# Access to the gain columns in the constant tile and to the scatter matrix's fp32 form in the expert combine

A Trainium2 kernel in raw Bass, reviewed for correctness before it was run.

## The reference

~~~python
import math
import jax, jax.numpy as jnp
from jax import lax
import numpy as np
D_MODEL = 1024
BATCH = 1
SEQ = 256
DEPTH = 2
MLA_HEADS = 8
MLA_Q_LORA = 512
MLA_KV_LORA = 256
MLA_NOPE = 128
MLA_ROPE = 64
MLA_V = 128
ROPE_THETA = 10000.0
DIFF_HEADS = 8
DIFF_HEAD_DIM = 64
D_FF_DENSE = 2816
N_EXPERTS = 8
TOP_K = 2
D_FF_EXPERT = 3584
Q_BLOCK = 128
EPS = 1e-6
N_DENSE = (DEPTH + 1) // 2
N_MOE = DEPTH // 2
W_CQ = MLA_Q_LORA
W_CKV = MLA_KV_LORA
W_KR = MLA_ROPE
W_DQ = DIFF_HEADS * 2 * DIFF_HEAD_DIM
W_DK = DIFF_HEADS * 2 * DIFF_HEAD_DIM
W_DV = DIFF_HEADS * 2 * DIFF_HEAD_DIM
D_IN = W_CQ + W_CKV + W_KR + W_DQ + W_DK + W_DV
MLA_OUT = MLA_HEADS * MLA_V
DIFF_OUT = DIFF_HEADS * 2 * DIFF_HEAD_DIM
kernel_name = "hybrid_mla_diffattn_gated_moe_encoder"
def rms_norm(x, gain):
    xf = x.astype(jnp.float32)
    y = xf * lax.rsqrt(jnp.mean(xf * xf, axis=-1, keepdims=True) + EPS)
    return (y * gain.astype(jnp.float32)).astype(x.dtype)
def apply_rope(x, pos):
    half = x.shape[-1] // 2
    inv_freq = ROPE_THETA ** (-jnp.arange(half, dtype=jnp.float32) / half)
    ang = pos.astype(jnp.float32)[..., None] * inv_freq
    ang = ang.reshape(ang.shape[:2] + (1,) * (x.ndim - 3) + (half,))
    cos, sin = jnp.cos(ang), jnp.sin(ang)
    xf = x.astype(jnp.float32)
    x1, x2 = xf[..., :half], xf[..., half:]
    return jnp.concatenate([x1 * cos - x2 * sin, x2 * cos + x1 * sin], axis=-1).astype(x.dtype)
def alibi_slopes():
    return 2.0 ** (-8.0 * jnp.arange(1, DIFF_HEADS + 1, dtype=jnp.float32) / DIFF_HEADS)
def to_blocks(a):
    b, s = a.shape[:2]
    a = a.reshape((b, s // Q_BLOCK, Q_BLOCK) + a.shape[2:])
    return jnp.moveaxis(a, 1, 0)
def from_blocks(a):
    a = jnp.moveaxis(a, 0, 1)
    return a.reshape((a.shape[0], a.shape[1] * a.shape[2]) + a.shape[3:])
def mla_attention(c_q, c_kv, k_rope, pos, q_norm_g, kv_norm_g, w_uq, w_ukv,
                  qn_nope_g, qn_rope_g, kn_nope_g, kn_rope_g):
    b, s, _ = c_q.shape
    q = (rms_norm(c_q, q_norm_g) @ w_uq).reshape(b, s, MLA_HEADS, MLA_NOPE + MLA_ROPE)
    kv = (rms_norm(c_kv, kv_norm_g) @ w_ukv).reshape(b, s, MLA_HEADS, MLA_NOPE + MLA_V)
    q_nope = rms_norm(q[..., :MLA_NOPE], qn_nope_g)
    q_rope = apply_rope(rms_norm(q[..., MLA_NOPE:], qn_rope_g), pos)
    k_nope = rms_norm(kv[..., :MLA_NOPE], kn_nope_g)
    v = kv[..., MLA_NOPE:]
    k_r = apply_rope(rms_norm(k_rope, kn_rope_g), pos)
    scale = (MLA_NOPE + MLA_ROPE) ** -0.5
    def block(args):
        qn, qr = args
        sc = (jnp.einsum('bqhn,bkhn->bhqk', qn, k_nope)
              + jnp.einsum('bqhr,bkr->bhqk', qr, k_r))
        p = jax.nn.softmax(sc.astype(jnp.float32) * scale, axis=-1).astype(v.dtype)
        return jnp.einsum('bhqk,bkhv->bqhv', p, v)
    o = from_blocks(lax.map(block, (to_blocks(q_nope), to_blocks(q_rope))))
    return o.reshape(b, s, MLA_OUT)
def diff_attention(q, k, v, pos, qn_g, kn_g, lam_q1, lam_k1, lam_q2, lam_k2,
                   subln_g, lambda_init):
    b, s, _ = q.shape
    q = rms_norm(q.reshape(b, s, DIFF_HEADS, 2, DIFF_HEAD_DIM), qn_g)
    k = rms_norm(k.reshape(b, s, DIFF_HEADS, 2, DIFF_HEAD_DIM), kn_g)
    v = v.reshape(b, s, DIFF_HEADS, 2 * DIFF_HEAD_DIM)
    lam = (jnp.exp(jnp.sum(lam_q1.astype(jnp.float32) * lam_k1.astype(jnp.float32)))
           - jnp.exp(jnp.sum(lam_q2.astype(jnp.float32) * lam_k2.astype(jnp.float32)))
           + lambda_init)
    slopes = alibi_slopes()
    pos_f = pos.astype(jnp.float32)
    scale = DIFF_HEAD_DIM ** -0.5
    def block(args):
        qb, pq = args
        sc = jnp.einsum('bqhcd,bkhcd->bhcqk', qb, k).astype(jnp.float32) * scale
        dist = jnp.abs(pq[:, :, None] - pos_f[:, None, :])
        sc = sc - slopes[None, :, None, None, None] * dist[:, None, None]
        p = jax.nn.softmax(sc, axis=-1)
        w = (p[:, :, 0] - lam * p[:, :, 1]).astype(v.dtype)
        return jnp.einsum('bhqk,bkhv->bqhv', w, v)
    o = from_blocks(lax.map(block, (to_blocks(q), to_blocks(pos_f))))
    o = rms_norm(o, subln_g) * (1.0 - lambda_init)
    return o.reshape(b, s, DIFF_OUT)
def swiglu(h, w_gate, w_up, w_down):
    return (jax.nn.silu(h @ w_gate) * (h @ w_up)) @ w_down
def moe_swiglu(h, w_router, w_gate_e, w_up_e, w_down_e):
    b, s, d = h.shape
    t = h.reshape(b * s, d)
    logits = (t @ w_router).astype(jnp.float32)
    top_vals, top_idx = lax.top_k(logits, TOP_K)
    top_w = jax.nn.softmax(top_vals, axis=-1)
    combine = jnp.sum(jax.nn.one_hot(top_idx, N_EXPERTS, dtype=jnp.float32)
                      * top_w[..., None], axis=1).astype(t.dtype)
    out = jnp.zeros_like(t)
    for e in range(N_EXPERTS):
        y = swiglu(t, w_gate_e[e], w_up_e[e], w_down_e[e])
        out = out + combine[:, e:e + 1] * y
    return out.reshape(b, s, d)
def setup_inputs(seed: int = 0) -> dict:
    key = jax.random.key(seed)
    keys = iter(jax.random.split(key, 64))
    def w(shape, fan_in):
        return jax.random.normal(next(keys), shape, jnp.float32) * (fan_in ** -0.5)
    def gain(shape):
        return 1.0 + 0.02 * jax.random.normal(next(keys), shape, jnp.float32)
    def small(shape, std):
        return std * jax.random.normal(next(keys), shape, jnp.float32)
    L = DEPTH
    return {
        "x": jax.random.normal(next(keys), (BATCH, SEQ, D_MODEL), jnp.float32),
        "positions": jnp.broadcast_to(jnp.arange(SEQ, dtype=jnp.int32), (BATCH, SEQ)),
        "attn_norm_g": gain((L, D_MODEL)),
        "w_in": w((L, D_MODEL, D_IN), D_MODEL),
        "w_gate": w((L, D_MODEL, 2 * D_MODEL), D_MODEL),
        "mla_q_norm_g": gain((L, MLA_Q_LORA)),
        "mla_kv_norm_g": gain((L, MLA_KV_LORA)),
        "mla_w_uq": w((L, MLA_Q_LORA, MLA_HEADS * (MLA_NOPE + MLA_ROPE)), MLA_Q_LORA),
        "mla_w_ukv": w((L, MLA_KV_LORA, MLA_HEADS * (MLA_NOPE + MLA_V)), MLA_KV_LORA),
        "mla_qn_nope_g": gain((L, MLA_NOPE)),
        "mla_qn_rope_g": gain((L, MLA_ROPE)),
        "mla_kn_nope_g": gain((L, MLA_NOPE)),
        "mla_kn_rope_g": gain((L, MLA_ROPE)),
        "diff_qn_g": gain((L, DIFF_HEAD_DIM)),
        "diff_kn_g": gain((L, DIFF_HEAD_DIM)),
        "diff_lam_q1": small((L, DIFF_HEAD_DIM), 0.1),
        "diff_lam_k1": small((L, DIFF_HEAD_DIM), 0.1),
        "diff_lam_q2": small((L, DIFF_HEAD_DIM), 0.1),
        "diff_lam_k2": small((L, DIFF_HEAD_DIM), 0.1),
        "diff_subln_g": gain((L, 2 * DIFF_HEAD_DIM)),
        "w_branch_a": w((L, MLA_OUT, D_MODEL), MLA_OUT),
        "w_branch_b": w((L, DIFF_OUT, D_MODEL), DIFF_OUT),
        "w_out": w((L, D_MODEL, D_MODEL), D_MODEL),
        "ffn_norm_g": gain((L, D_MODEL)),
        "dense_w_gate": w((N_DENSE, D_MODEL, D_FF_DENSE), D_MODEL),
        "dense_w_up": w((N_DENSE, D_MODEL, D_FF_DENSE), D_MODEL),
        "dense_w_down": w((N_DENSE, D_FF_DENSE, D_MODEL), D_FF_DENSE),
        "moe_w_router": w((N_MOE, D_MODEL, N_EXPERTS), D_MODEL),
        "moe_w_gate": w((N_MOE, N_EXPERTS, D_MODEL, D_FF_EXPERT), D_MODEL),
        "moe_w_up": w((N_MOE, N_EXPERTS, D_MODEL, D_FF_EXPERT), D_MODEL),
        "moe_w_down": w((N_MOE, N_EXPERTS, D_FF_EXPERT, D_MODEL), D_FF_EXPERT),
    }
def reference(x, positions, attn_norm_g, w_in, w_gate, mla_q_norm_g, mla_kv_norm_g,
              mla_w_uq, mla_w_ukv, mla_qn_nope_g, mla_qn_rope_g, mla_kn_nope_g,
              mla_kn_rope_g, diff_qn_g, diff_kn_g, diff_lam_q1, diff_lam_k1,
              diff_lam_q2, diff_lam_k2, diff_subln_g, w_branch_a, w_branch_b, w_out,
              ffn_norm_g, dense_w_gate, dense_w_up, dense_w_down, moe_w_router,
              moe_w_gate, moe_w_up, moe_w_down):
    splits = [W_CQ, W_CQ + W_CKV, W_CQ + W_CKV + W_KR, W_CQ + W_CKV + W_KR + W_DQ,
              W_CQ + W_CKV + W_KR + W_DQ + W_DK]
    for layer in range(DEPTH):
        h = rms_norm(x, attn_norm_g[layer])
        c_q, c_kv, k_rope, dq, dk, dv = jnp.split(h @ w_in[layer], splits, axis=-1)
        o_a = mla_attention(c_q, c_kv, k_rope, positions,
                            mla_q_norm_g[layer], mla_kv_norm_g[layer],
                            mla_w_uq[layer], mla_w_ukv[layer],
                            mla_qn_nope_g[layer], mla_qn_rope_g[layer],
                            mla_kn_nope_g[layer], mla_kn_rope_g[layer])
        lambda_init = 0.8 - 0.6 * math.exp(-0.3 * layer)
        o_b = diff_attention(dq, dk, dv, positions, diff_qn_g[layer], diff_kn_g[layer],
                             diff_lam_q1[layer], diff_lam_k1[layer],
                             diff_lam_q2[layer], diff_lam_k2[layer],
                             diff_subln_g[layer], lambda_init)
        g_a, g_b = jnp.split(jax.nn.sigmoid(h @ w_gate[layer]), 2, axis=-1)
        merged = g_a * (o_a @ w_branch_a[layer]) + g_b * (o_b @ w_branch_b[layer])
        x = x + merged @ w_out[layer]
        h = rms_norm(x, ffn_norm_g[layer])
        j = layer // 2
        if layer % 2 == 0:
            x = x + swiglu(h, dense_w_gate[j], dense_w_up[j], dense_w_down[j])
        else:
            x = x + moe_swiglu(h, moe_w_router[j], moe_w_gate[j], moe_w_up[j], moe_w_down[j])
    return x
_drawn_inputs = setup_inputs
def setup_inputs(seed=0):
    import zlib
    import numpy as np
    out = dict(_drawn_inputs(seed))
    spreads = {}
    factors = {'mla_q_norm_g': 8.0,
     'mla_kv_norm_g': 8.0,
     'mla_qn_nope_g': 8.0,
     'mla_qn_rope_g': 8.0,
     'mla_kn_nope_g': 8.0,
     'mla_kn_rope_g': 4.492,
     'diff_qn_g': 2.972,
     'diff_subln_g': 3.701}
    for name, (base, spread) in spreads.items():
        noise = np.random.default_rng([zlib.crc32(name.encode()), seed]).standard_normal(out[name].shape)
        drawn = base * np.exp(spread * noise) if base else spread * noise
        out[name] = __import__('jax').numpy.asarray(drawn.astype(out[name].dtype))
    for name, factor in factors.items():
        out[name] = (out[name] * factor).astype(out[name].dtype)
    return out
~~~

## The kernel before

This version read memory that it had not written, or went out of bounds:

~~~text
RuntimeError: Attempt to read data for sbuf tensor gn_50 (id: 7) accessed memory that's potentially conflicting with
  - cst_49 (line 177, 
~~~

Parts that the change does not touch are left out, as marked.

~~~python
from contextlib import ExitStack
import numpy as np
import concourse.bass as bass
from concourse import mybir
F32 = mybir.dt.float32
F32R = mybir.dt.float32r
BF16 = mybir.dt.bfloat16
U32 = mybir.dt.uint32
I32 = mybir.dt.int32
ALU = mybir.AluOpType
ACT = mybir.ActivationFunctionType
AX = mybir.AxisListType
P = 128
T = 256
TT = T // P
D = 1024
DB = D // P
DEPTH = 2
HEADS = 8
QLB, KLB = 4, 2
ROPE = 64
HALF = ROPE // 2
EPS = 1e-6
MLA_SCALE = float((128 + 64) ** -0.5)
DIFF_SCALE = float(64 ** -0.5)
EXPERTS = 8
EXP_CHUNKS = 3584 // 512
CAP = P
MAX_ROUNDS = -(-T // CAP)
TWO_PI_HI, TWO_PI_MID = 6.28125, 0.0019350051879882812
TWO_PI_LO = float(2 * np.pi - 6.28125 - 0.0019350051879882812)
PI_IN = 3.1415925
ROUND = 12582912.0
LAMBDA_INIT = [0.8 - 0.6 * float(np.exp(-0.3 * l)) for l in range(DEPTH)]
# ... lines 35 to 40 left out
GAIN, GAIN_COLS = columns(("attn", DB), ("ffn", DB), ("q_lat", QLB), ("kv_lat", KLB), ("qn", 1), ("kn", 1),
                          ("dq", 1), ("dk", 1), ("sub", 1))
CONST, CONST_COLS = columns(("ident", P), ("gains", DEPTH * GAIN_COLS), ("slope", HEADS), ("inv_freq", HALF), ("rope_g", DEPTH * 2 * ROPE),
                            ("before", P), ("ones", P), ("slot_no", CAP), ("first_wins", EXPERTS), ("row_no", TT))
STAT, STAT_COLS = columns(("kv", TT), ("kr", TT), ("cq", TT), ("dq0", 16), ("dk0", 16), ("qr", 16), ("qn0", 8),
                          ("kn0", 8), ("kn1", 8), ("qn1", 8), ("dq1", 16), ("dk1", 16), ("ob", 16))
GROUP = dict(kv=256, kr=64, cq=512, dq0=64, dk0=64, qr=64, qn0=128, kn0=128, kn1=128, qn1=128, dq1=64, dk1=64, ob=128)
PIECES = dict(cq=(0, 3), kv=(1, 2), dq0=(4, 5), dk0=(6, 7), qr=(8,), v=(9,), qn0=(10,), kn=(11,),
              dv0=(12, 13), qn1=(14,), dq1=(15, 16), dv1=(17, 18), dk1=(19, 20), g0=(21, 22), g1=(23, 24), g2=(25, 26),
              g3=(27, 28), a0=(29, 30), a1=(31, 32), b0=(33, 34), b1=(35, 36), o=(37, 38, 39, 40))
ATT_PIECES = 41
FF_CHUNKS = 6
DENSE = [("g", 0, 0), ("g", 0, 1), ("u", 0, 0), ("u", 0, 1)]
# ... lines 54 to 56 left out
DENSE_AT = ATT_PIECES
ATT_AT = [0, ATT_PIECES + len(DENSE)]
PRE = 2 * ATT_PIECES + len(DENSE)
PIECE = 2048
KV_WIDTH = KLB * P + ROPE
RAW, HIGH = 6, 4
# ... lines 63 to 67 left out
SUMMED = ("dq0", "dk0", "qr", "qn0", "kn0", "kn1", "qn1", "dq1", "dk1")
SQUARED = ("kv", "cq", "dq0", "dk0", "qr", "qn0", "kn0", "kn1", "qn1", "dq1", "dk1")
SCALED = ("kv", "cq", "dq0", "dk0", "qn0", "kn0", "kn1", "qn1", "dq1", "dk1")
CHUNKS = ("kv", "cq", "dq0", "dk0", "qr", "qn0", "kn0", "kn1", "qn1", "dq1", "dk1")
OPERANDS = ("KR", "dq0a", "dq0b", "dk0a", "dk0b", "qn0a", "qn0b", "qra", "qrb", "kn0a", "kn0b", "kn1a", "kn1b",
            "qn1a", "qn1b", "dq1a", "dq1b", "dk1a", "dk1b")
FROM_LATENTS = ("qr", "qn0", "qn1", "kn0", "kn1")
VALUES = ("v0.0", "v0.1", "v1.0", "v1.1", "dv0.0", "dv0.1", "dv1.0", "dv1.1")
def nth(order, l, name):
    return l * len(order) + order.index(name) + 1
BANKS = ("proj0", "proj1", "proj2", "score0", "score1", "trans0", "trans1", "ctx")
# ... lines 79 to 99 left out
        for h in range(HEADS):
            put(l, f"score{h % 2}", f"S{h}")
        for d in range(HEADS):
            put(l, "score0", f"E{d}.0")
            put(l, "score1", f"E{d}.1")
        n = 2
        for name in ("qn1", "dq1", "dv1", "dk1", "g0", "g1", "g2", "g3", "a0"):
            for t in range(TT):
                put(l, f"proj{n % 3}", f"{name}.{t}")
                n += 1
        put(l, "proj2", "a1.0")
        put(l, "score0", "a1.1")
        put(l, "score1", "b0.0")
        put(l, "proj0", "b1.0")
        put(l, "proj1", "b1.1")
        put(l, "proj2", "o1.1")
        turned = ["KV", "cqa", "cqb", "KR", "dq0a", "dq0b", "dk0a", "dk0b", "qn0a", "qn0b", "qra", "qrb", "kn0a",
                  "kn0b", "kn1a", "kn1b"]
        for u in range(2 * HEADS):
            turned += [f"W{u}"] + {1: ["qn1a", "qn1b"], 3: ["dq1a", "dq1b"], 8: ["dk1a", "dk1b"]}.get(u, [])
        turned += ["ob0", "ob1", "ob2", "ob3", "m0", "m1", "m2", "m3"]
        for n, name in enumerate(turned):
            put(l, f"trans{n % 2}", name)
        put(l, "score0", "o0.0")
        put(l, "score1", "o0.1")
        turns(l, "f")
        if l % 2 == 0:
            n = 0
            for c in range(FF_CHUNKS):
                for m in "gu":
                    for t in range(TT):
                        put(l, f"proj{n % 3}", f"ff{m}{c}.{t}")
                        n += 1
                put(l, "trans0", *(f"h{c}.{j}" for j in range(2 if c < FF_CHUNKS - 1 else 1)))
            put(l, "score0", "acc0.0")
            put(l, "score1", "acc0.1")
            put(l, "trans1", "acc1.0")
            put(l, "ctx", "acc1.1")
        else:
            put(l, "trans1", "logit")
            put(l, "proj1", "warm")
            put(l, "proj2", "rank")
    return jobs, used
JOBS, MOE_START = bank_table()
GRAN = 2048
GRANS = EXPERTS * EXP_CHUNKS * 6
PER_EXPERT = EXP_CHUNKS * 6
WS, HS = 14, 6
EARLY = 3
def along(k, rnd, per_rnd, e=0, per_e=0):
    v = k
    for reg, per in ((rnd, per_rnd), (e, per_e)):
        v = v + reg * per if isinstance(reg, int) else reg * per + v
    return v
def first_round(rnd):
    return isinstance(rnd, int) and rnd == 0
def gran(k, rnd, e=0):
    return along(k, rnd, GRANS, e, PER_EXPERT)
def step_no(c, rnd, e=0):
    return along(c, rnd, EXPERTS * EXP_CHUNKS, e, EXP_CHUNKS)
def step_use(name, s, rnd, e=0):
    return step_no(MOE_START.get(name, 0) + s, rnd, e)
def first_gran(s):
    return 6 * s - 2 if s else 0
MOE_USES = dict(ctx=(9, 1), trans1=(9, 1), proj2=(10, 1), score0=(9, 1), score1=(8, 1))
COMBINED = ((("ctx", EXPERTS), ("trans1", EXPERTS)), (("score0", EXPERTS), ("proj2", EXPERTS + 1)))
STORED = EXPERTS - 1
ZERO_ROW = STORED * CAP
def bank_use(bank, k, rnd, e=0):
    per_rnd, per_e = MOE_USES[bank]
    return along(MOE_START[bank] + k, rnd, per_rnd, e, per_e)
SBUF_AT = 16512
def build(nc, x_rows, pos_row, pos_col, const, lam_vecs, w_pre, ffn_row, w_router, w_exp, out, h_rows, y_rows):
    with ExitStack() as ctx:
        def sem(name):
            return ctx.enter_context(nc.semaphore(name))
        def place(name, shape, at, dt=F32):
            return nc.alloc_sbuf_tensor_at(name, [P] + shape, dt, offset=at)
        top = [SBUF_AT]
        def keep(name, shape, dt=F32):
            t = place(name, shape, top[0], dt)
            n = 4
            for s in shape:
                n *= s
            top[0] += -(-n // 32) * 32
            return t
        cst = keep("cst", [CONST_COLS])
        gn = place("gn", [DEPTH, GAIN_COLS], SBUF_AT + 4 * CONST["gains"][0])
        lams = keep("lams", [DEPTH, 8])
        poscf = keep("poscf", [TT])
        marks = keep("marks", [8])
        eps = keep("eps", [1])
        mx, nmx, sums, rcp = (keep(n, [12]) for n in ("mx", "nmx", "sums", "rcp"))
        ss, ms, ry, rq = (keep(n, [STAT_COLS]) for n in ("ss", "ms", "ry", "rq"))
        ssx, msx, epsx, rsx, rqx = (keep(n, [2 * DEPTH, TT]) for n in ("ssx", "msx", "epsx", "rsx", "rqx"))
        rt = keep("rt", [6, TT, EXPERTS])
        sc1 = keep("sc1", [8, TT])
        back = keep("back", [5, 2, TT])
        back_at = keep("back_at", [2, TT], U32)
        cnt = keep("cnt", [EXPERTS + 8])
        nrnd = keep("nrnd", [1], I32)
        slots_of = keep("slots_of", [TT, EXPERTS + 2])
        wt = keep("wt", [TT, EXPERTS + 2])
        wr = keep("wr", [DB * EXPERTS])
        pair = keep("pair", [TT, 2])
        w_next, w_now = keep("w_next", [1]), keep("w_now", [1])
        idx = keep("idx", [1], U32)
        selb = keep("selb", [TT * EXPERTS], BF16)
        x_tok = keep("x_tok", [TT, D])
        raw_at = [top[0] + n * 4 * PIECE for n in range(RAW)]
        raw = [keep(f"raw{n}", [PIECE]) for n in range(RAW)]
        low = [place(f"raw{n}_r", [PIECE], raw_at[n], F32R) for n in range(RAW)]
        high = [keep(f"hi{n}", [PIECE], F32R) for n in range(HIGH)]
        base = top[0]
        K = 1024
        dqT = place("dqT", [HEADS, T], base)
        dkT = place("dkT", [HEADS, T], base + 8 * K)
        v_diff = place("v_diff", [TT, D], base + 16 * K)
        dprob = place("dprob", [2, 2, TT, T], base + 24 * K)
        sq = place("sq", [TT, 512], base + 24 * K)
        rop = place("rop", [2, 512], base + 28 * K)
        prob = place("prob", [2, TT, T], base + 28 * K)
        probT = place("probT", [2, TT, T], base + 32 * K)
        zb = place("zb", [2, TT, 512], base + 36 * K)
        merged = place("merged", [TT, D], base + 36 * K)
        qnT = place("qnT", [HEADS, T], base + 44 * K)
        knT = place("knT", [HEADS, T], base + 52 * K)
        gates = place("gates", [TT, 2 * D], base + 44 * K)
        qrT = place("qrT", [HEADS // 2, T], base + 60 * K)
        v_mla = place("v_mla", [TT, D], base + 64 * K)
        ob = place("ob", [TT, D], base + 64 * K)
        hT_hi, hT_lo = (place(n, [DB, T], base + at * K, F32R) for n, at in (("hT_hi", 72), ("hT_lo", 80)))
        obT_hi, obT_lo = (place(n, [DB, T], base + at * K, F32R) for n, at in (("obT_hi", 72), ("obT_lo", 80)))
        oaT_hi, oaT_lo = (place(n, [DB, T], base + at * K, F32R) for n, at in (("oaT_hi", 88), ("oaT_lo", 96)))
        mgT_hi, mgT_lo = (place(n, [DB, T], base + at * K, F32R) for n, at in (("mgT_hi", 88), ("mgT_lo", 96)))
        lat_hi, lat_lo = (place(n, [KLB + QLB, T], base + at * K, F32R) for n, at in (("lat_hi", 88), ("lat_lo", 96)))
        krT = place("krT", [T], base + 104 * K)
        blank = place("blank", [P], base + 104 * K)
        dist = place("dist", [TT, T], base + 105 * K)
        tabs = place("tabs", [2, 2, TT, ROPE], base + 107 * K)
        cs = place("cs", [2, TT, HALF], base + 109 * K)
        rspare = place("rspare", [512], base + 109 * K + 512)
        junk = place("junk", [D], base + 109 * K + 512, BF16)
        lamv = place("lamv", [DEPTH, 4, 64], base + 44 * K)
        posr = place("posr", [T], base + 46 * K, I32)
        posc = place("posc", [TT], base + 47 * K, I32)
        prow = place("prow", [T], base + 48 * K)
        negd = place("negd", [TT, T], base + 50 * K)
        ang, revs = (place(n, [TT, HALF], base + at * K) for n, at in (("ang", 52), ("revs", 53)))
        silu = place("silu", [TT, 512], base + 16 * K)
        hid = place("hid", [TT, 512], base + 20 * K)
        hidT = [place(n, [4, T], base + at * K, F32R) for n, at in (("dhT_hi", 24), ("dhT_lo", 28))]
        w_at = [base + n * 8 * K for n in range(4)] + [raw_at[1], raw_at[2], raw_at[3]] \
            + [base + (36 + n * 8) * K for n in range(4)] + [raw_at[4], raw_at[5], raw_at[0]]
        w_raw = [place(f"w_raw{n}", [GRAN], at)[:] for n, at in enumerate(w_at)]
        w_low = [place(f"w_raw{n}_r", [GRAN], at, F32R)[:] for n, at in enumerate(w_at)]
        w_hi = [high[(PRE + n) % HIGH] for n in range(HIGH)] + [place(f"hi{4 + n}", [GRAN], base + (68 + 8 * n) * K, F32R) for n in range(HS - HIGH)]
        hT32 = place("hT32", [DB, T], base + 68 * K)
        grow = place("grow", [D], base + 32 * K)
        y_sent = place("y_sent", [D], base + 32 * K)
        y_hi = place("y_hi", [D], base + 32 * K, F32R)
        he_hi, he_lo = (place(n, [DB, CAP], base + at * K, F32R) for n, at in (("he_hi", 84), ("he_lo", 88)))
        hidT_hi, hidT_lo = (place(n, [4, CAP], base + at * K, F32R) for n, at in (("hidT_hi", 92), ("hidT_lo", 94)))
        hidT_end = [place(n, [4, CAP], base + at * K, F32R) for n, at in (("hidT_end_hi", 84), ("hidT_end_lo", 86))]
        silu_e, hid_e = place("silu_e", [4 * P], base + 96 * K), place("hid_e", [4 * P], base + 98 * K)
        G = place("G", [TT, CAP], base + 100 * K)
        S = place("S", [T], base + 102 * K, F32R)
        S32 = place("S32", [T], base + 102 * K)
        htok = place("htok", [TT, D], base + 104 * K)
        ranks = place("ranks", [2, P], base + 76 * K, BF16)
        herow = place("herow", [D], base + 104 * K)
        y_lo = place("y_lo", [D], base + 108 * K, F32R)
        zeros = place("zeros", [D], base + 108 * K)
        junk_r = place("junk_r", [D], base + 84 * K, BF16)
        ps = {b: ctx.enter_context(nc.psum_tensor(f"ps_{b}", [P, 2 * T], F32)) for b in BANKS}
        full = {b: sem(f"{b}_full") for b in BANKS}
        free = {b: sem(f"{b}_free") for b in BANKS}
        piece_full = [sem(f"piece_full{n}") for n in range(RAW)]
        first_full = sem("first_full")
        first_hi = sem("first_hi")
        first_lo = sem("first_lo")
        piece_hi = sem("piece_hi")
        piece_lo = sem("piece_lo")
        hi_used = sem("hi_used")
        piece_used = sem("piece_used")
        ident_in = sem("ident_in")
        x_in = [sem(f"x_in{n}") for n in range(3)]
        const_in = sem("const_in")
        blank_set = sem("blank_set")
        pos_in = sem("pos_in")
        row_in = sem("row_in")
        eps_set = sem("eps_set")
        angle_ready = sem("angle_ready")
        sin_ready = sem("sin_ready")
        lam_dot = sem("lam_dot")
        lam_exp = sem("lam_exp")
        x_ready = sem("x_ready")
        xs_ready = sem("xs_ready")
        rsx_ready = sem("rsx_ready")
        h_hi_ready = sem("h_hi_ready")
        h_ready = sem("h_ready")
        sq_ready = sem("sq_ready")
        summed = sem("summed")
        squared = sem("squared")
        scaled = sem("scaled")
        rope_in = sem("rope_in")
        rotated_q = sem("rotated_q")
        kr_in = sem("kr_in")
        rotated_k = sem("rotated_k")
        lat_hi_ready = sem("lat_hi_ready")
        lat_ready = sem("lat_ready")
        operand = sem("operand")
        value = sem("value")
        mla_max = sem("mla_max")
        mla_exp = sem("mla_exp")
        mla_prob = sem("mla_prob")
        diff_max = sem("diff_max")
        diff_exp = sem("diff_exp")
        diff_prob = sem("diff_prob")
        probT_ready = sem("probT_ready")
        oa_hi_ready = sem("oa_hi_ready")
        oa_ready = sem("oa_ready")
        ob_copied = sem("ob_copied")
        ob_squared = sem("ob_squared")
        ob_scaled = sem("ob_scaled")
        ob_hi_ready = sem("ob_hi_ready")
        ob_ready = sem("ob_ready")
        gate_ready = sem("gate_ready")
        merged_ready = sem("merged_ready")
        mg_hi_ready = sem("mg_hi_ready")
        mg_ready = sem("mg_ready")
        ff_silu = sem("ff_silu")
        ff_hid = sem("ff_hid")
        ff_hi_ready = sem("ff_hi_ready")
        ff_ready = sem("ff_ready")
        router_act = sem("router_act")
        router_dve = sem("router_dve")
        silu_ready = sem("silu_ready")
        hid_ready = sem("hid_ready")
        route_exp_in = sem("route_exp_in")
        route_exp_out = sem("route_exp_out")
        sel_ready = sem("sel_ready")
        rounds_ready = sem("rounds_ready")
        gather_ready = sem("gather_ready")
        weights_ready = sem("weights_ready")
        rows_stored = sem("rows_stored")
        idx_ready = sem("idx_ready")
        herow_in = sem("herow_in")
        y_hi_ready = sem("y_hi_ready")
        zeros_set = sem("zeros_set")
        y_stored = sem("y_stored")
        back_ready = sem("back_ready")
        back_in = sem("back_in")
        back_added = sem("back_added")
        rows_gained = sem("rows_gained")
# ... lines 355 to 367 left out
        def c_(name):
            a, b = CONST[name]
            return cst[:, a:b]
        def g_(l, name, j=0):
            a = GAIN[name][0] + j
            return gn[:, l, a:a + 1]
        def blk(ap, b, n=P):
            return ap[:, b * n:(b + 1) * n]
# ... lines 376 to 396 left out
        def _(sp):
            a, b = CONST["ident"][0], CONST["gains"][1]
            sp.dma_start(cst[:, a:b], const[:, a:b]).then_inc(ident_in, 16)
            rows = x_rows.rearrange("(t p) d -> p t d", p=P)
            sp.dma_start(x_tok[:, :, 256:512], rows[:, :, 256:512]).then_inc(x_in[1], 16)
# ... lines 402 to 411 left out
            load(3)
            sp.dma_start(cst[:, b:], const[:, b:]).then_inc(const_in, 16)
            for dst, src in ((lamv[:], lam_vecs), (posr[:], pos_row), (posc[:], pos_col)):
                sp.dma_start(dst, src).then_inc(pos_in, 16)
# ... lines 416 to 453 left out
        def _(pe):
# ... lines 455 to 466 left out
            def open_(l, name):
                return take(*JOBS[l, name])
            def mm(o, lhsT, rhs, k, n):
                m = nc.tensor.matmul(o, lhsT, rhs, start=(k == 0), stop=(k == n - 1))
                if k < n - 1:
# ... lines 472 to 541 left out
            def attention(l):
# ... lines 543 to 573 left out
                def pair_scores(u):
# ... lines 575 to 578 left out
                    for v, o, _ in pair:
                        for q in range(TT):
                            mm(o[:, q * T:(q + 1) * T], qnT[:, v, q * P:(q + 1) * P], knT[:, v], q, 4)
                    for q in range(TT):
                        for v, o, r in pair:
                            m = mm(o[:, q * T:(q + 1) * T], qrT[r, v // 2, q * P:(q + 1) * P], krT[r, :], TT + q, 4)
                            if q == TT - 1:
                                m.then_inc(full[JOBS[l, f"S{v}"][0]], 1)
                def scores(u):
                    d = u - HEADS
                    pe.wait_ge(operand, nth(OPERANDS, l, f"dk{d // 4}b"))
                    for c in range(2):
# ... lines 591 to 593 left out
                        for q in range(TT):
                            m = mm(o[:, q * T:(q + 1) * T], dqT[r, d, q * P:(q + 1) * P], dkT[r, d], 0, 1)
                        m.then_inc(full[bank], 1)
                def turn_prob(u):
# ... lines 598 to 604 left out
                def weigh(u):
                    pe.wait_ge(probT_ready, l * 2 * HEADS + u + 1)
                    o = open_(l, f"C{u}")
                    if u < HEADS:
                        pe.wait_ge(value, nth(VALUES, l, f"v{u // 4}.1"))
                        for k in range(TT):
                            m = mm(o[:, 0:T], blk(v_mla[:, k], u), probT[:, u % 2, k], k, TT)
                    else:
                        d = u - HEADS
                        pe.wait_ge(value, nth(VALUES, l, f"dv{d // 4}.1"))
                        for q in range(TT):
                            for k in range(TT):
                                m = mm(o[:, q * P:(q + 1) * P], probT[:, u % 2, k, q * P:(q + 1) * P],
                                       blk(v_diff[:, k], d), k, TT)
                    m.then_inc(full["ctx"], 1)
# ... lines 620 to 776 left out
                    if c:
                        turn_hid(c - 1, 0)
                    in_("g", c, 1, 0)
                    in_("g", c, 1, 1)
                    if c:
                        turn_hid(c - 1, 1)
                    for part in range(2):
                        for t in range(TT):
                            in_("u", c, part, t)
                    if c:
                        down(c - 1, 0, (0, 1), (0, 1))
                        down(c - 1, 1, (0, 1), (0, 1))
                c = FF_CHUNKS - 1
                in_("g", c, 0, 0)
                turn_hid(c - 1, 0)
                in_("g", c, 0, 1)
                turn_hid(c - 1, 1)
                in_("u", c, 0, 0)
                in_("u", c, 0, 1)
                down(c - 1, 0, (0, 1), (0, 1))
                turn_hid(c, 0)
                down(c - 1, 1, (0,), (0, 1))
                down(c, 0, (0,), (0, 1))
                down(c - 1, 1, (1,), (0, 1))
                turn_x(l + 1, "x", 0)
                turn_x(l + 1, "x", 1)
                down(c, 0, (1,), (0, 1))
            def route(l):
                pe.wait_ge(row_in, 32)
                o = open_(l, "logit")
                for k in range(DB):
                    if k == DB // 2:
                        turn_x(l, "f", 2)
                        turn_x(l, "f", 3)
                    if k % 4 == 0:
                        pe.wait_ge(router_act, k // 4 + 1)
                    if k % 4 == 2:
                        pe.wait_ge(router_dve, k // 4 + 1)
                    for t in range(TT):
                        m = mm(o[:, t * EXPERTS:(t + 1) * EXPERTS], hT32[:, k, t * P:(t + 1) * P], blk(wr, k, EXPERTS),
                               k + t, DB + TT - 1)
                m.then_inc(full["trans1"], 1)
                settle()
                warm(l, "warm", 20)
                pe.wait_ge(sel_ready, 1)
                o = open_(l, "rank")
                E = EXPERTS
                mm(o[:, 0:E], ranks[:, 0], selb[:, 0:E], 0, 1)
                mm(o[:, E:2 * E], ranks[:, 0], selb[:, E:2 * E], 0, 2)
                mm(o[:, E:2 * E], ranks[:, 1], selb[:, 0:E], 1, 2)
                mm(o[:, 2 * E:4 * E], ranks[:, 1], selb[:, 0:2 * E], 0, 1).then_inc(full["proj2"], 1)
            def gather(bank_value):
                pe.wait_ge(rows_gained, 1)
                pe.wait_ge(gather_ready, 1)
                for half, bank in enumerate(("ctx", "trans1")):
                    o = take(bank, bank_value(bank))
                    for b in range(4):
                        for t in range(TT):
                            c = (half * 4 + b) * P
                            m = mm(o[:, b * CAP:(b + 1) * CAP], htok[:, t, c:c + P], G[:, t], t, TT)
                    m.then_inc(full[bank], 1)
            def turn_rows(number, bank_value):
                pe.wait_ge(herow_in, number)
                for half, bank in enumerate(("ctx", "trans1")):
                    o = take(bank, bank_value(bank))
                    for b in range(4):
                        c = (half * 4 + b) * P
                        m = nc.tensor.transpose(o[:, b * CAP:(b + 1) * CAP], herow[:, c:c + P], c_("ident"))
                    m.then_inc(full[bank], 1)
            def slot_columns(ready, value):
                pe.wait_ge(weights_ready, ready)
                o = take("proj2", value)
                for t in range(TT):
                    m = mm(o[:, 0:2], G[:, t], pair[:, t], t, TT)
                m.then_inc(full["proj2"], 1)
            def scatter_matrix(value):
                o = take("proj2", value)
                for t in range(TT):
                    m = nc.tensor.transpose(o[:, t * P:(t + 1) * P], G[:, t], c_("ident"))
                m.then_inc(full["proj2"], 1)
            def combine(t, half, bank, value):
                o = take(bank, value)
                c = slice(half * 512, (half + 1) * 512)
                if half == 0:
                    for n, y in enumerate((y_hi, y_lo)):
                        m = mm(o[:], S[:, t * P:(t + 1) * P], y[:, c], n, 2)
                else:
                    m = mm(o[:], S32[:, t * P:(t + 1) * P], y_sent[:, c], 0, 1)
                m.then_inc(full[bank], 1)
            def experts(rnd):
                def three(o, a_hi, a_lo, w_h, w_l, first, last):
                    m = nc.tensor.matmul(o, a_hi, w_h, start=first, stop=False)
                    if owed:
                        m.then_inc(owed.pop(0), 1)
                    nc.tensor.matmul(o, a_lo, w_h, start=False, stop=False)
                    return nc.tensor.matmul(o, a_hi, w_l, start=False, stop=last)
                def granule(k, e):
                    pe.wait_ge(gran_lo, gran(k + 1, rnd, e))
                    return w_hi[k % HS][:], w_low[k % WS]
                def project(m_, s, e):
                    o = take(f"proj{m_}", step_use(f"proj{m_}", s, rnd, e))
                    for half in range(2):
                        if m_ == 0 and s % EXP_CHUNKS == 0:
                            pe.wait_ge(he_ready, along(2 * (s // EXP_CHUNKS) + half + 1, rnd, 2 * EXPERTS, e, 2))
                        h, lo_ = granule(first_gran(s) + 2 * m_ + half, e)
                        for k in range(4):
                            kk = half * 4 + k
                            m = three(o[:], he_hi[:, kk], he_lo[:, kk], blk(h, k, 512), blk(lo_, k, 512),
                                      kk == 0, kk == DB - 1)
                        if half == 0:
                            m.then_inc(gran_done, 1)
                    m.then_inc(full[f"proj{m_}"], 1)
                    release(gran_done)
                def hid_parts(s, e):
                    return hidT_end if isinstance(e, int) and e and s == EXP_CHUNKS - 1 else (hidT_hi, hidT_lo)
                def turn(s, e):
                    pe.wait_ge(hid_ready, step_use("hid", s + 1, rnd, e))
                    o = take("trans0", step_use("trans0", s, rnd, e))
                    for f in range(4):
                        m = nc.tensor.transpose(o[:, f * CAP:(f + 1) * CAP], hid_e[:, f * P:(f + 1) * P], c_("ident"))
                        if owed and f < 3:
                            m.then_inc(owed.pop(0), 1)
                    m.then_inc(full["trans0"], 1)
                def down(s, k0, e):
                    c = s % EXP_CHUNKS
                    if c == 0:
                        for b in range(2):
                            take(f"score{b}", bank_use(f"score{b}", s // EXP_CHUNKS, rnd, e))
                    pe.wait_ge(hid_turned, step_no(s + 1, rnd, e))
                    x_h, x_l = hid_parts(s, e)
                    if isinstance(e, int) and e and c == EXP_CHUNKS - 1:
                        parts = [granule(k0 + half, e) for half in range(2)]
                        for b in range(2):
                            for f in range(4):
                                h, lo_ = parts[f // 2]
                                at_ = slice(f % 2 * D + b * 512, f % 2 * D + (b + 1) * 512)
                                m = three(ps[f"score{b}"][:], x_h[:, f], x_l[:, f], h[:, at_], lo_[:, at_],
                                          False, f == 3)
                                if b and f == 1:
                                    m.then_inc(gran_done, 1)
                            m.then_inc(full[f"score{b}"], 1)
                        release(gran_done)
                        return
                    for half in range(2):
                        h, lo_ = granule(k0 + half, e)
                        if half and isinstance(e, int) and e and s == EXP_CHUNKS - 2:
                            turn(s + 1, e)
                        order = [(k, b) for k in range(2) for b in range(2)]
                        if half and c == EXP_CHUNKS - 1:
                            order = [(k, b) for b in range(2) for k in range(2)]
                        for k, b in order:
                            f = half * 2 + k
                            at_ = slice(k * D + b * 512, k * D + (b + 1) * 512)
                            m = three(ps[f"score{b}"][:], x_h[:, f], x_l[:, f], h[:, at_], lo_[:, at_],
                                      c == 0 and f == 0, c == EXP_CHUNKS - 1 and f == 3)
                            if c == EXP_CHUNKS - 1 and f == 3:
                                m.then_inc(full[f"score{b}"], 1)
                        if half == 0 or c < EXP_CHUNKS - 1:
                            m.then_inc(gran_done, 1)
                        else:
                            release(gran_done)
                def step(s, e):
                    if s == 4 and not isinstance(e, int):
                        slot_columns(along(2, rnd, EXPERTS, e, 1), bank_use("proj2", 1, rnd, e))
                    project(0, s, e)
                    if s:
                        turn(s - 1, e)
                    project(1, s, e)
                    if s == EXP_CHUNKS - 1 and not isinstance(e, int):
                        turn_rows(along(16, rnd, 16 * EXPERTS, e, 16), lambda bank: bank_use(bank, 1, rnd, e))
                    if s:
                        down(s - 1, first_gran(s) + 4, e)
                def first_columns():
                    slot_columns(along(1, rnd, EXPERTS), bank_use("proj2", 0, rnd))
                if first_round(rnd):
# ... lines 952 to 995 left out
        def _(act):
# ... lines 997 to 1003 left out
            A = nc.scalar.activation
# ... lines 1005 to 1356 left out
            def experts(rnd):
# ... lines 1358 to 1372 left out
                def outputs(e):
                    act.wait_ge(y_stored, along(16, rnd, 16 * STORED, e, 16))
                    for b in range(2):
                        y = y_hi if isinstance(e, int) and b == 0 else y_sent
                        o = fresh(f"score{b}", bank_use(f"score{b}", 0, rnd, e))
                        A(y[:, b * 512:(b + 1) * 512], o[:], ACT.Identity, scale=w_now[:, 0:1]).then_inc(y_hi_ready, 1)
# ... lines 1379 to 1445 left out
        def _(dve):
            V = nc.vector
# ... lines 1448 to 1866 left out
            def route(l):
# ... lines 1868 to 1871 left out
                E = EXPERTS
# ... lines 1873 to 1891 left out
                gained(1).then_inc(rows_gained, 1)
                a, b = CONST["before"][0], CONST["ones"][1]
                V.tensor_copy(ranks[:].rearrange("p a b -> p (a b)"), cst[:, a:b])
                o = of(l, "logit")
                lg = o[:, 0:TT * E].rearrange("p (a b) -> p a b", a=TT)
# ... lines 1897 to 1934 left out
            def count_rounds(l):
                E = EXPERTS
# ... lines 1937 to 2132 left out
        def _(pool):
            G_ = nc.gpsimd
            def tables(l):
                a, _ = CONST["rope_g"]
                for which in range(2):
                    g1, g2 = (cst[:, a + (l * 2 + which) * ROPE + n * HALF:a + (l * 2 + which) * ROPE + (n + 1) * HALF]
                              .unsqueeze(1).broadcast_to((P, TT, HALF)) for n in range(2))
                    cos, sin = cs[:, 0], cs[:, 1]
# ... lines 2141 to 2201 left out
            def store_rows(rnd, e):
                pool.wait_ge(y_hi_ready, along(2 * e + 2, rnd, 2 * EXPERTS))
                pool.dma_start(y_rows[e * CAP:(e + 1) * CAP, :], y_sent[:]).then_inc(y_stored, 16)
            def fetch_back(rnd):
                pool.wait_ge(back_ready, along(1, rnd, 1))
# ... lines 2207 to 2226 left out
            with pool.If(n > 1):
                with pool.Fori(1, n) as rnd:
# ... lines 2229 to 2233 left out
                    fetch_back(rnd)
def constants(f, gains):
    c = np.zeros((P, CONST_COLS), np.float32)
    def put(name, a):
        c[:, CONST[name][0]:CONST[name][1]] = a
    p = np.arange(P)
    put("ident", np.eye(P))
    put("gains", gains.reshape(P, -1))
    put("ones", 1.0)
    put("before", p[:, None] < p[None, :])
# ... lines 2244 to 2251 left out
def layout(a):
    f = {k: np.asarray(v) for k, v in a.items()}
    L = DEPTH
# ... lines 2255 to 2258 left out
    def twice(v):
        return cols(np.concatenate([v, v], axis=1))
    gains = np.concatenate([cols(f["attn_norm_g"]), cols(f["ffn_norm_g"]), cols(f["mla_q_norm_g"]),
                            cols(f["mla_kv_norm_g"]), cols(f["mla_qn_nope_g"]), cols(f["mla_kn_nope_g"]),
                            twice(f["diff_qn_g"]), twice(f["diff_kn_g"]), cols(f["diff_subln_g"])], axis=2)
# ... lines 2264 to 2298 left out
    E, C = EXPERTS, EXP_CHUNKS
# ... lines 2300 to 2307 left out
    return dict(
        x_rows=f["x"][0], pos_row=np.repeat(pos, P, axis=0), pos_col=pos.reshape(TT, P).T, const=constants(f, gains),
        lam_vecs=np.broadcast_to(lam[None], (P, L, 4, 64)), w_pre=w_pre,
        ffn_row=np.broadcast_to(f["ffn_norm_g"][1][None], (P, D)), w_router=w_router, w_exp=w_exp)
def kernel(**inputs):
# ... lines 2313 to 2316 left out
    args = [nc.dram_tensor(k, v.shape, mybir.dt.from_np(v.dtype), kind="ExternalInput").ap() for k, v in arrays.items()]
    out = nc.dram_tensor("out_rows", (T, D), F32, kind="ExternalOutput").ap()
    h_rows = nc.dram_tensor("h_rows", (T, D), F32).ap()
    y_rows = nc.dram_tensor("y_rows", (ZERO_ROW + 1, D), F32).ap()
# ... lines 2321 to 2324 left out
~~~

## The change

The packed constant tile already holds the norm gains, and the scatter matrix is already in SBUF as float32r. The change drops the two extra tensors placed over those bytes. The gains are now reached through a rearranged slice of `cst`. The fp32 combine matmul now reads `S` through a bitcast, so each byte is read under the tensor that wrote it, with no copy or extra SBUF.

~~~diff
--- before.py
+++ after.py
@@ -183,9 +183,9 @@
                 n *= s
             top[0] += -(-n // 32) * 32
             return t
         cst = keep("cst", [CONST_COLS])
-        gn = place("gn", [DEPTH, GAIN_COLS], SBUF_AT + 4 * CONST["gains"][0])
+        gn = cst[:, CONST["gains"][0]:CONST["gains"][1]].rearrange("p (l g) -> p l g", l=DEPTH)
         lams = keep("lams", [DEPTH, 8])
         poscf = keep("poscf", [TT])
         marks = keep("marks", [8])
         eps = keep("eps", [1])
@@ -263,9 +263,8 @@
         hidT_end = [place(n, [4, CAP], base + at * K, F32R) for n, at in (("hidT_end_hi", 84), ("hidT_end_lo", 86))]
         silu_e, hid_e = place("silu_e", [4 * P], base + 96 * K), place("hid_e", [4 * P], base + 98 * K)
         G = place("G", [TT, CAP], base + 100 * K)
         S = place("S", [T], base + 102 * K, F32R)
-        S32 = place("S32", [T], base + 102 * K)
         htok = place("htok", [TT, D], base + 104 * K)
         ranks = place("ranks", [2, P], base + 76 * K, BF16)
         herow = place("herow", [D], base + 104 * K)
         y_lo = place("y_lo", [D], base + 108 * K, F32R)
@@ -860,9 +859,9 @@
                 if half == 0:
                     for n, y in enumerate((y_hi, y_lo)):
                         m = mm(o[:], S[:, t * P:(t + 1) * P], y[:, c], n, 2)
                 else:
-                    m = mm(o[:], S32[:, t * P:(t + 1) * P], y_sent[:, c], 0, 1)
+                    m = mm(o[:], S[:, t * P:(t + 1) * P].bitcast(F32), y_sent[:, c], 0, 1)
                 m.then_inc(full[bank], 1)
             def experts(rnd):
                 def three(o, a_hi, a_lo, w_h, w_l, first, last):
                     m = nc.tensor.matmul(o, a_hi, w_h, start=first, stop=False)
~~~

## The check

The check is the build for the chip, then a run in the instruction-level simulator with its race detector on. The run must end, and the outputs must be finite and agree with the reference within bounds. The ways it can end:

A. it passes
B. a data race: two accesses to the same memory (SBUF, PSUM or DRAM) that nothing orders, a PSUM bank conflict among them
C. a semaphore race: a wait that different increments can meet, or an increment or clear that is not ordered with a wait and can change what the wait sees
D. deadlock or hang: instructions wait on each other for ever, whether the build finds the cycle, the simulator stops, or the run times out
E. NaN or inf turns up in an output or on the way
F. wrong values: finite, but they differ from the reference by more than the check allows
G. a read of memory that was never written or still holds another tile's data, or an access out of bounds
H. the build refuses the kernel: no space, an operand or instruction that the hardware rules do not allow, or a check of the builder such as low-precision accumulation
I. the chip stops the program with an error

## The review, before the run

**The old failure.** `gn` was placed at `SBUF_AT + 4 * CONST["gains"][0]`, inside `cst`. Only the DMA `sp.dma_start(cst[:, a:b], const[:, a:b])` writes those bytes, and it writes them as `cst`, as far as the printed lines show. The simulator tracks which tensor owns written bytes, so the `gn` read was refused. `S32` over `S` was the same fault later in the run: its only visible use was the combine matmul, and nothing shown writes it. Both are gone.

**The new `gn`.**
- The constant columns are ident 0:128 and gains 128:182, that is 2 layers of 27 columns (8+8+4+2+5).
- The view maps (l, g) to column 128 + 27l + g. This matches `gains.reshape(P, -1)` and the concatenation order attn, ffn, q, kv, qn, kn, dq, dk, sub.
- `g_` returns `gn[:, l, a:a + 1]`, still [128, 1] with one row step on the partition dimension, so it is a legal scalar operand. Other code indexes rearranged access patterns the same way, for example `rows[:, :, 256:512]`.

**Ordering of the gains.** The first DMA moves columns 0:182 and increments `ident_in`. The second moves `cst[:, b:]`, which is disjoint. Gains should be applied to transposed data, and each transpose reads `c_("ident")` from that first DMA. A reader that waits on a transpose's `full` semaphore is therefore ordered after it, provided PE waits on `ident_in`. That wait is in omitted lines.

**The new `S` read.** `S[:, t * P:(t + 1) * P].bitcast(F32)` keeps element size, shape and alignment. Both operands of that matmul are then F32, since `y_sent` is F32. Reading rounded float32r data as fp32 should need no rounding of the producer; the opposite direction would. If the scatter matrix is one-hot, as its use suggests, the values are exact either way. `mm(..., 0, 1)` sets start and stop, so the bank starts clean.

**`y_hi` over `y_sent`.** This is the remaining overlay closest to the old fault.
- With an integer `e`, `outputs` writes `y_hi[:, 0:512]` for b = 0 and `y_sent[:, 512:1024]` for b = 1.
- `combine` reads `y_hi` and `y_lo` for half 0 and `y_sent[:, 512:1024]` for half 1. The bytes are disjoint and each half is read under its writer.
- `store_rows` reads all of `y_sent`. This is safe only if the integer `e` is the last, unstored expert. `STORED = EXPERTS - 1` and the wait `along(16, rnd, 16 * STORED, e, 16)` fit that: e = 7 waits for 16 + 112 = 128.

**Other overlays.** `raw`/`raw_r` and `w_raw`/`w_raw_r` appear to be rewritten in place under the float32r name before PE reads them. `he`/`hidT_end` and `v_mla`/`ob` have separate writers and separate lifetimes.

**Banks per round.**
- ctx and trans1, in the first round: one gather, seven `turn_rows`, one combine, so 9.
- proj2: eight `slot_columns`, one `scatter_matrix` (use 8), one combine (use 9), so 10.
- score0: eight outputs and one combine, so 9.
- All match `MOE_USES`. The change touches no semaphore.

**Space.** The kept tiles end at 114144 bytes. Adding 112 KiB gives 228832, below the 229376 bytes that the Trainium skill's SBUF page gives per partition. The removed tensors used `place`, so no address moves.

**Numerics.** Half 0 uses a hi/lo float32r pair and half 1 uses plain fp32. Experts use three products, and the router uses `hT32` in fp32. Nothing here is coarse.

**Least trust.** The ordering of half 1's fp32 read of `y_sent` deserves the least. PE must wait for ACT's second `y_hi_ready` increment, and that wait is in omitted lines. The old fault also stopped the run early, so later code in this form is less proven.

Chances: A 0.67, B 0.06, C 0.03, D 0.03, E 0.01, F 0.07, G 0.08, H 0.04, I 0.01.

Forecast: A.

## The result

The version passed the check. It also gave the right result on a Trainium2 chip.

## Why

**The earlier run names the first fault.** The version before stopped with `Attempt to read data for sbuf tensor gn_50`, in conflict with `cst_49`. `gn` was a second tensor placed inside `cst`, at `SBUF_AT + 4 * CONST["gains"][0]`. Those bytes arrive through `sp.dma_start(cst[:, a:b], const[:, a:b])`, under the name `cst`. The data was there, but it belonged to another tensor. The new version reads the same bytes as a view of `cst`, and that refusal is gone.

**The view picks the same columns.** The gains are 54 columns, 128 to 182, two layers of 27. `rearrange("p (l g) -> p l g", l=DEPTH)` puts layer l, gain g at column 128 + 27l + g. The host fills them with `gains.reshape(P, -1)`, where layer is the outer index. Grouping as `(g l)` would have sent it to 128 + 2g + l and given finite wrong values (not run).

**The load is ordered before its readers.** The first DMA carries identity and gains together and increments `ident_in`; the second, `cst[:, b:]`, starts at column 182 and does not touch them. Any waits on `ident_in` are in left-out lines. The run passed with the race detector on, so it reported no unordered read of the gains in that run.

**The scatter matrix.** `S32` was placed over `S`, and no printed line writes it; its one printed use was the half-1 matmul of `combine`. That matmul now reads `S[:, t * P:(t + 1) * P].bitcast(F32)`, so the bytes are read under `S`. Both types are 4 bytes, so shape, offset and alignment stay, and both operands are F32, since `y_sent` is F32. Half 0 keeps float32r on both sides, with `y_hi` and `y_lo`. Using `S` without the bitcast in half 1 would have paired float32r with F32 (not run).

**An overlay that stays.** `y_hi` and `y_sent` still share `base + 32 * K`. In the printed lines, reads follow the writer's name. For an integer `e`, `outputs` writes columns 0:512 as `y_hi` and 512:1024 as `y_sent`. `combine` reads `y_hi` for half 0 and `y_sent` for half 1. Reading half 0 as `y_sent` there would be the old fault in a new place (not run).

**No address moves.** Both removed tensors came from `place`, which does not advance `top[0]`. The kept tiles end at 114176, and the highest printed overlay ends 112 KiB later, at 228864, below 229376. No semaphore or bank use changes.

**What is not settled.** The old run stopped at `gn`, so it does not show that `S32` would have failed. No run shown has one edit without the other. The writer of `S`, and PE's wait for ACT's write of `y_sent`, are in left-out lines. The pass covers them only as a whole.

## On a chip

A simulator pass by itself leaves real engine timing open. Here a Trainium2 run also gave the right result, but no repeated runs are shown. Nothing shown says how the chip's matmul treats float32r bytes read as fp32, beyond that result.

## The review in hindsight

The forecast was right. The deciding step was reading the old failure as a matter of ownership: "Only the DMA `sp.dma_start(cst[:, a:b], const[:, a:b])` writes those bytes, and it writes them as `cst`", which holds for the printed lines. From there the review checked that the new gain read goes through the tensor that the DMA wrote, and that columns 128 + 27l + g match the host's order. The writer of `S` is not printed, so it could not check that one. It also looked at `y_hi` over `y_sent`, a remaining overlay of a similar kind, and matched the reads of `combine` to their writers half by half; for `store_rows` it rested on the integer `e` being the last expert.

Two flaws are real. The space count is 32 bytes low: `keep` counts 4 bytes per element for the bf16 `selb` too, so the ends are 114176 and 228864, and the conclusion stands. And "`S32` over `S` was the same fault later in the run" is stated as fact. The old run stopped at `gn`, so nothing showed that the `S32` read was ever refused. It is a sound inference from the placement, and should have been marked as one.

## What to carry to other kernels

When a read is refused as conflicting with another tensor, look for two tensors placed over the same bytes. If both names are meant for the same data, read it through a view or bitcast of the tensor that wrote it, and check that the read is ordered after that write. If they are meant for different data, their lifetimes may overlap, and a view would hide the fault. Then search the kernel for every other overlay of that kind, because the first error stops the run and hides the rest. For each overlay that stays, match each read to the name its writer used, range by range. For a new view, work out one element's column from the host layout, since a wrong grouping can build and read valid bytes.
